# A change to a kernel

A Trainium2 kernel in raw Bass. Each change is traced through the code before it is run; then its result is given, and at the end why.

## The inputs

From the reference program:

~~~python
D_MODEL = 1024
BATCH = 1
SEQ = 256
DEPTH = 4
N_MIXERS = 3
PLE_DIM = 256
D_FF = 2816
EPS = 1e-6
HG_HEADS = 8
HG_DK = D_MODEL // HG_HEADS
HG_DV = D_MODEL // HG_HEADS
HG_CHUNK = 64
ML_HEADS = 4
ML_DQK = D_MODEL // 2 // ML_HEADS
ML_DV = D_MODEL // ML_HEADS
ML_CHUNK = 64
ML_GATE_CAP = 15.0
SW_HEADS = 16
SW_KV_HEADS = 4
SW_GROUP = SW_HEADS // SW_KV_HEADS
SW_HD = 64
WINDOW = 128
SW_BLOCK = 128
N_A = (DEPTH + 2) // 3
N_B = (DEPTH + 1) // 3
N_C = DEPTH // 3
DEPTH_2 = 1
HEAD_DIM = 64
BRANCH_WIDTH = D_MODEL // 2
A_GROUPS = ((128, 1), (512, 4), (2048, 16))
A_HEADS = BRANCH_WIDTH // HEAD_DIM
B_HEADS = BRANCH_WIDTH // HEAD_DIM
B_KV_HEADS = B_HEADS // 4
M_HEADS = 4
M_HEAD_DIM = BRANCH_WIDTH // M_HEADS
N_MEM = 256
GRID_W = 64
ROPE_THETA = 10000.0
Q_BLOCK = 128
NORM_EPS = 1e-6
NEG_INF = -1e30
N_BRANCHES = 3
A_QKV = 3 * len(A_GROUPS) * A_HEADS * HEAD_DIM
B_Q = B_HEADS * HEAD_DIM
B_KV = B_KV_HEADS * HEAD_DIM
M_Q = M_HEADS * M_HEAD_DIM
def setup_inputs(seed=0):
    out = dict(first_inputs(seed))
    for name, value in second_inputs(seed + 1).items():
        if name != "x":
            out[name + "_2"] = value
    return out
def setup_inputs(seed=0):
    import zlib
    import numpy as np
    out = dict(_drawn_inputs(seed))
    spreads = {}
    factors = {'hg_g_norm': 3.362,
     'ml_norm': 6.156,
     'sw_q_norm': 8.0,
     'sw_k_norm': 8.0,
     'sw_sinks': 117.573,
     'b_merge_2': 3.172,
     'q_norm_2': 3.883,
     'k_norm_2': 14.668,
     'g_mem_2': 9.524,
     'w_br_a_2': 3.67,
     'g_post_2': 5.481}
    for name, (base, spread) in spreads.items():
        noise = np.random.default_rng([zlib.crc32(name.encode()), seed]).standard_normal(out[name].shape)
        drawn = base * np.exp(spread * noise) if base else spread * noise
        out[name] = __import__('jax').numpy.asarray(drawn.astype(out[name].dtype))
    for name, factor in factors.items():
        out[name] = (out[name] * factor).astype(out[name].dtype)
    return out
~~~

## The kernel

This version passes the check below. Parts that the changes do not touch are left out, as marked.

~~~python
from contextlib import ExitStack
import numpy as np
import concourse.bass as bass
from concourse import mybir
F32 = mybir.dt.float32
F32R = mybir.dt.float32r
U8 = mybir.dt.uint8
ALU = mybir.AluOpType
ACT = mybir.ActivationFunctionType
AX_X = mybir.AxisListType.X
P = 128
T = 256
TB = T // P
D_MODEL = 1024
KC = D_MODEL // P
# ... lines 16 to 36 left out
UNIT = 2048
RAW = 4
SPLIT = 3
BANKS = 4
# ... lines 41 to 134 left out
    for half in range(2):
        for part in range(3):
# ... lines 137 to 257 left out
def build(nc, phases, x_t, p_t, mem_t, weights, smalls_d, post_rows, c_common, c_levels, c_swa, c_second, out):
    begin = starts(phases)
    NU = begin[-1]["units"]
    with ExitStack() as ctx:
# ... lines 262 to 282 left out
        S = sb("scratch", [P, 18176])
        ps = ctx.enter_context(nc.psum_tensor("ps", [P, 8, 512], F32))
# ... lines 285 to 299 left out
        weights_split = sem("weights_split")
        weights_used = sem("weights_used")
        bank_read = sem("bank_read")
# ... lines 303 to 325 left out
        mo_ready = sem("mo_ready")
# ... lines 327 to 335 left out
        def rcols(i):
            return sum(k not in ("ffn", "ple") for k, _ in phases[:i])
# ... lines 338 to 340 left out
        def bank(e, ring=BANKS):
            return ps[:, e % ring, :]
        def pair_of(e, ring=BANKS):
# ... lines 344 to 390 left out
        HG_SQ, HG_RS, HG_GATE = chunks(5 * UNIT, KC), chunks(4 * UNIT, KC), chunks(0, KC)
# ... lines 392 to 469 left out
        def dilated_groups(half):
            out = []
            QA, KA, VA = SE_A[half]
            for hp in range(2):
                for n in range(TB):
                    g = dict(slots=2, width=512, k0=0, scale=HD ** -0.5, scores=[], values=[], masked=True, hp=hp, n=n)
                    own_block = slice(n * P, (n + 1) * P)
                    for a, col, keys in ((0, 0, slice(0, T)), (1, 256, own_block), (2, 384, own_block)):
# ... lines 478 to 497 left out
        for i, (kind, _) in enumerate(phases):
            names = {"hg": "lbdiff lbexp sig forget qsilu qk diag level masked copied o sq sums logs rs gate prod",
                     "ml": "wif gates lin soft row cols ucol bcast arg exp scores w num den guard gexp nrm h sq sums rs done gate prod",
                     "sw": "sq sums rs qk",
                     "second": "xfinal memhi memready memsq memsum memsums memrs memcols sq sums rs x rot swapped roped gate gated mhi mlo merge merged high low post fsq fin frs block turned vturn"
# ... lines 503 to 513 left out
        def _(sp):
# ... lines 515 to 523 left out
            with sp.Fori(1, rounds) as it:
                for i in range(RAW):
                    sp.wait_ge(weights_split, RAW * it + (i + 1 - RAW))
                    sp.dma_start(raw[:, i, :], weights[RAW * it + i]).then_inc(raw_full[i], 16)
            for n in range(rounds * RAW, NU):
                sp.wait_ge(weights_split, n + 1 - RAW)
                sp.dma_start(raw[:, n % RAW, :], weights[n]).then_inc(raw_full[n % RAW], 16)
            for u in range(4):
                sp.wait_ge(out_ready, u + 1)
                cols = slice(256 * u, 256 * (u + 1))
# ... lines 534 to 536 left out
        def _(pool):
            def swap_halves(i):
                e0 = at(i, "banks")
                for r in range(12):
                    u = 9 + 9 * (r // 6) + r % 6
                    pool.wait_ge(bank_read, e0 + u + 5)
# ... lines 543 to 552 left out
            for i, (kind, layer) in enumerate(phases):
# ... lines 554 to 567 left out
        def _(pe):
            def passes(w, a, k, wc, ac, w_first):
                for wp, ap in ((w_hi, a[0]), (w_lo, a[0]), (w_hi, a[1])):
                    weight = wp[:, w, wc]
                    act = ap[:, k, ac]
                    yield (weight, act) if w_first else (act, weight)
            def project(n, e, a, operand_ready=None, by=1, ring=BANKS, besides={}, order=range(KC)):
                pe.wait_ge(weights_split, n + 1)
                pe.wait_ge(bank_read, e + 1 + BANKS - ring)
                for place, k in enumerate(order):
                    if place in besides:
                        besides[place]()
                    if operand_ready:
                        pe.wait_ge(operand_ready[0], operand_ready[1] + place // by + 1)
                    for half in range(2):
                        wc = slice(k * 256 + half * P, k * 256 + (half + 1) * P)
                        for j, (l, r) in enumerate(passes(n % SPLIT, a, k, wc, slice(0, T), True)):
                            last = nc.tensor.matmul(bank(e, ring)[:, half * T:(half + 1) * T], l, r,
                                                    start=(place == 0 and j == 0 and half == 0),
                                                    stop=(place == KC - 1 and j == 2), skip_group_check=True)
                last.then_inc(weights_used, 1)
            def project_tokens(n, e, a, ring=BANKS, besides={}, operand_ready=None, second_bank=None, first_block=None):
                pe.wait_ge(weights_split, n + 1)
                pe.wait_ge(bank_read, e + 1 + BANKS - ring)
                for b in range(TB):
                    for k in range(KC):
                        if k % 2 == 0 and 4 * b + k // 2 in besides:
                            besides[4 * b + k // 2]()
                        if operand_ready and b == 0:
                            pe.wait_ge(operand_ready, k // 2 + 1)
                        wc = slice(k * 256, (k + 1) * 256)
                        for j, (l, r) in enumerate(passes(n % SPLIT, a, k, wc, slice(b * P, (b + 1) * P), False)):
                            o = bank(e, ring) if b == 0 or second_bank is None else ps[:, second_bank, :]
# ... lines 601 to 604 left out
                last.then_inc(weights_used, 1)
            def rows(n, a, slot, first, last_unit, cleared=None):
                pe.wait_ge(weights_split, n + 1)
                for c in range(KC):
                    if cleared and c % 2 == 0:
                        pe.wait_ge(cleared[0], cleared[1] + cleared[2] * (c // 2))
                    for k in range(2):
                        wc = slice(k * D_MODEL + c * P, k * D_MODEL + (c + 1) * P)
                        for j, (l, r) in enumerate(passes(n % SPLIT, a, slot + k, wc, slice(0, T), True)):
                            last = nc.tensor.matmul(ps[:, 4 + c // 2, (c % 2) * T:(c % 2 + 1) * T], l, r,
                                                    start=(first and k == 0 and j == 0 and c % 2 == 0),
                                                    stop=(last_unit and k == 1 and j == 2), skip_group_check=True)
                last.then_inc(weights_used, 1)
            def norm_sums(i):
                if i == 0:
                    pe.wait_ge(consts_loaded, 16)
                if phases[i][0] == "ple":
                    pe.wait_ge(bank_read, at(i, "banks") + 4)
# ... lines 623 to 638 left out
            def ffn(i):
                n0, e0, h0 = at(i, "units"), at(i, "banks"), at(i, "hidden")
                x0 = KC * i
                def up(j, operand_ready=None, parts=False):
                    w, e = (n0 + j) % SPLIT, e0 + j
                    pe.wait_ge(*((first_split, 1) if parts else (weights_split, n0 + j + 1)))
                    pe.wait_ge(bank_read, e + 1)
                    for k in range(KC):
                        if parts and k == KC // 2:
                            pe.wait_ge(weights_split, n0 + j + 1)
                        if operand_ready:
                            pe.wait_ge(operand_ready, x0 + k + 1)
                        for half in range(2):
                            wc = slice(k * 256 + half * P, k * 256 + (half + 1) * P)
                            o = ps[:, up_bank(i, j) + half, :]
                            nc.tensor.matmul(o, w_hi[:, w, wc], both(XG[2][:, k]), start=(k == 0), stop=False,
                                             skip_group_check=True)
                            last = nc.tensor.matmul(o[:, T:2 * T], w_lo[:, w, wc], XG[0][:, k, :], start=False,
                                                    stop=(k == KC - 1), skip_group_check=True)
                    last.then_inc(weights_used, 1)
                def last_up(c):
                    return max(j for j in range(HCH) if acc_bank(i, c) // 2 == up_bank(i, j) // 2)
                def into(c, w, wc, j, start, folded):
                    o = ps[:, acc_bank(i, c), :]
                    a = hidden_parts(i, j)
                    if not folded:
                        nc.tensor.matmul(o, w_hi[:, w, wc], both(a), start=start, stop=False, skip_group_check=True)
                        return nc.tensor.matmul(o[:, T:2 * T], w_lo[:, w, wc], a[:, 0], start=False, stop=True,
                                                skip_group_check=True)
                    nc.tensor.matmul(o[:, 0:T], w_hi[:, w, wc], a[:, 0], start=False, stop=False, skip_group_check=True)
                    nc.tensor.matmul(o[:, 0:T], w_lo[:, w, wc], a[:, 0], start=False, stop=False, skip_group_check=True)
                    return nc.tensor.matmul(o[:, 0:T], w_hi[:, w, wc], a[:, 1], start=False, stop=True,
                                            skip_group_check=True)
                def first_down():
                    n = n0 + HCH
                    pe.wait_ge(weights_split, n + 1)
                    pe.wait_ge(hidden_ready, h0 + 2)
                    for c in sorted(range(KC), key=last_up):
                        pe.wait_ge(bank_read, e0 + last_up(c) + 5)
                        for k in range(2):
                            wc = slice(k * D_MODEL + c * P, k * D_MODEL + (c + 1) * P)
                            last = into(c, n % SPLIT, wc, k, start=(k == 0), folded=False)
                    last.then_inc(weights_used, 1)
                def down(d):
# ... lines 683 to 685 left out
                    pe.wait_ge(weights_split, n + 1)
# ... lines 687 to 689 left out
                    for c in range(c0 // P, c0 // P + 4):
                        for k in range(4):
                            wc = slice(k * 512 + c % 4 * P, k * 512 + (c % 4 + 1) * P)
                            last = into(c, n % SPLIT, wc, r0 // P + k, start=False, folded=folded)
                        if d == STEPS - 1 and c == 1:
                            last.then_inc(acc_ready, 1)
                    last.then_inc(weights_used, 1)
# ... lines 697 to 706 left out
            def ple(i):
                n0, e0, x0 = at(i, "units"), at(i, "banks"), KC * i
                pe.wait_ge(p_ready, at(i, "ple") + 1)
                rows(n0, MO, 4, True, True, cleared=(x_updated, x0 + 1, 1))
                pe.wait_ge(x_updated, x0 + KC - 1)
                project(n0 + 1, e0, XG, (xg_ready, x0), besides={6: lambda: norm_sums(i)}, order=arrival(i))
                project(n0 + 2, e0 + 1, XG)
                project(n0 + 3, e0 + 2, XG)
                pe.wait_ge(rstd_ready, i + 1)
                if phases[i + 1:i + 2] == [("second", 0)]:
                    pe.wait_ge(own[i + 1]["memrs"], 1)
                project(n0 + 4, e0 + 3, XG)
            def mixer_head(i):
                n0, e0 = at(i, "units"), at(i, "banks")
                project(n0, e0, XG, (xg_ready, KC * i), order=arrival(i))
                project(n0 + 1, e0 + 1, XG)
                norm_sums(i)
                project(n0 + 2, e0 + 2, XG)
                token_columns(i)
                project(n0 + 3, e0 + 3, XG)
# ... lines 727 to 732 stand in the diff
                mixer_head(i)
                for u in range(4, 8):
                    project(n0 + u, e0 + u, XG)
                def diagonal():
                    pe.wait_ge(bank_read, e0 + 8 + 4)
                    pe.wait_ge(m["forget"], 4)
                    pe.wait_ge(m["qsilu"], 4)
                    for g in range(16):
                        h, b = g // 2, g % 2
                        last = nc.tensor.matmul(ps[:, 2 + g // 4, (g % 4) * P:(g % 4 + 1) * P],
                                                HG_K[:, h, b * P:(b + 1) * P], HG_Q[:, h, b * P:(b + 1) * P],
                                                start=True, stop=True)
                    last.then_inc(m["diag"], 1)
                def level(l):
# ... lines 747 to 751 left out
                    for half in range(2):
                        pe.wait_ge(m["qk"], 2 * l + half + 1)
                        for g in range(8):
                            at_ = (8 * half + g) * P
                            queries = P if w == HD else HD
                            for t in range(P // queries):
                                own_half = slice(at_ + t * HD, at_ + t * HD + queries)
# ... lines 759 to 774 left out
                def outputs():
                    pe.wait_ge(bank_read, e0 + 12 + 4)
# ... lines 777 to 786 left out
                def square_sums(p):
                    if p >= 2:
                        pe.wait_ge(m["logs"], p - 1)
# ... lines 790 to 792 left out
                                                start=True, stop=True)
                    last.then_inc(m["sums"], 1)
                def both_sums(p):
                    square_sums(p)
                    square_sums(p + 1)
                project_tokens(n0 + 8, e0 + 8, XG, ring=2)
                diagonal()
                level(0)
                project_tokens(n0 + 9, e0 + 9, XG, ring=2)
                level(1)
                project_tokens(n0 + 10, e0 + 10, XG, ring=2, besides={4: lambda: level(2)})
                project_tokens(n0 + 11, e0 + 11, XG, ring=2, besides={2: lambda: level(3)})
# ... lines 805 to 815 stand in the diff
                mixer_head(i)
                pe.wait_ge(m["wif"], 1)
                for k in range(KC):
                    last = nc.tensor.matmul(ps[0:GATES, 4, 0:T], tiny[:, 4 * k:4 * k + GATES], x[:, k, :],
                                            start=(k == 0), stop=(k == KC - 1))
                last.then_inc(m["gates"], 1)
                for u in range(4, 8):
                    project_tokens(n0 + u, e0 + u, XG)
                pe.wait_ge(m["row"], 1)
                for b in range(TB):
                    last = nc.tensor.matmul(ps[:, 4, 4 * b:4 * b + 4], ML_ROWS[0:4, 4, b * P:(b + 1) * P],
                                            ident[0:4, 0:4], start=True, stop=True)
# ... lines 828 to 832 left out
                pe.wait_ge(bank_read, e0 + 8 + 4)
# ... lines 834 to 843 left out
                for h in range(ML_HEADS):
                    pe.wait_ge(m["w"], h + 1)
                    w0, w1 = ML_W[:, h, 0:T], ML_W[:, h, T:T + P]
                    for d in range(2):
                        v = ML_V[:, :, h * ML_DV + d * P:h * ML_DV + (d + 1) * P]
                        nc.tensor.matmul(ps[:, h, d * T:(d + 1) * T], v[:, 0], w0, start=True, stop=False,
                                         skip_group_check=True)
                        last = nc.tensor.matmul(ps[:, h, d * T + P:(d + 1) * T], v[:, 1], w1, start=False, stop=True,
                                                skip_group_check=True)
                    last.then_inc(m["num"], 1)
                    o = ps[:, 4 + h // 2, (h % 2) * T:(h % 2 + 1) * T]
                    nc.tensor.matmul(o, ones, w0, start=True, stop=False, skip_group_check=True)
                    nc.tensor.matmul(o[:, P:T], ones, w1, start=False, stop=True,
                                     skip_group_check=True).then_inc(m["den"], 1)
# ... lines 858 to 866 left out
                for u in range(8, 12):
                    project(n0 + u, e0 + u, XG)
                w_out(i, n0 + 12, e0 + 12)
            def group_steps(g0, groups):
                def scores(g):
# ... lines 872 to 874 left out
                    if "ready" in groups[g]:
                        pe.wait_ge(*groups[g]["ready"])
# ... lines 877 to 888 left out
                def values(g):
# ... lines 890 to 895 left out
                    for j in range(blocks):
                        for r, col, vs in heads:
                            v, block_ = vs[j]
                            last = nc.tensor.matmul(ps[r, 7, col:col + P], v, SE_PT[:, block_ * P:(block_ + 1) * P],
                                                    start=(j == 0 and col == 0), stop=(j == blocks - 1), skip_group_check=True)
                    last.then_inc(att["out"], 1)
                return scores, turn, values
            def attention(g0, groups, bufs):
                PR, PT = bufs
                def scores(g):
# ... lines 906 to 909 left out
                    if "ready" in groups[g]:
                        pe.wait_ge(*groups[g]["ready"])
# ... lines 912 to 915 left out
                def turn(g):
                    G = groups[g]
# ... lines 918 to 925 left out
                def values(g):
# ... lines 927 to 929 left out
                    for r, col, vs in groups[g]["values"]:
                        for j, (v, block_) in enumerate(vs):
# ... lines 932 to 936 left out
            def sw(i):
# ... lines 938 to 947 left out
                project(n0 + 4, e0 + 4, XG)
                groups = quad_groups(SW_QK, SW_QK[:, 8:10], SW_V, 4, True)
                for G in groups:
                    G["ready"] = (m["qk"], 2 + G["quad"])
                scores, turn, values = attention(att_before(i), groups, ATT_SW)
                def first_scores():
                    pe.wait_ge(m["rs"], 4)
                    scores(0)
                    sums(4)
                pe.wait_ge(bank_read, e0 + 4 + 4)
                project_tokens(n0 + 5, e0 + 5, XG, besides={5: first_scores, 6: lambda: scores(1)})
                pe.wait_ge(bank_read, e0 + 6 + 4)
# ... lines 960 to 965 left out
                project(n0 + 6, e0 + 6, MO, (mo_ready, 4 * rcols(i)), by=2,
                        besides={1: lambda: turn(7), 3: lambda: values(6), 4: lambda: values(7)})
                for u in range(1, 4):
                    project(n0 + 6 + u, e0 + 6 + u, MO)
# ... lines 970 to 972 left out
            def second(i):
                m = own[i]
                n0, e0 = at(i, "units"), at(i, "banks")
                project(n0, e0, MO, (m["memready"], 0))
                project(n0 + 1, e0 + 1, MO, besides={4: lambda: norm_sums(i)})
# ... lines 978 to 982 left out
                project_tokens(n0 + 2, e0 + 2, MO)
                token_columns(i)
                project_tokens(n0 + 3, e0 + 3, MO)
                project(n0 + 4, e0 + 4, XG, (xg_ready, KC * i))
                project(n0 + 5, e0 + 5, XG)
                project(n0 + 6, e0 + 6, XG)
# ... lines 989 to 1004 left out
                project(n0 + 7, e0 + 7, XG, besides={3: b_sums})
                project(n0 + 8, e0 + 8, XG)
                pe.wait_ge(bank_read, e0 + 9 + 4)
                first = memory_and_b()
                for G in first[2:]:
                    G["ready"] = (m["roped"], 3)
                for half in range(2):
# ... lines 1012 to 1017 left out
                    for u in range(9):
                        n, e = n0 + u0 + u, e0 + u0 + u
                        if u < 6:
                            project(n, e, XG, ring=2, besides={2: b_rotations} if u + half == 0 else {})
                        else:
                            project_tokens(n, e, XG, ring=2)
# ... lines 1024 to 1030 left out
                for u in range(6):
                    project(n0 + 27 + u, e0 + 27 + u, XG, ring=2)
# ... lines 1033 to 1036 left out
                pe.wait_ge(bank_read, e0 + 33 + 4)
                n, e = n0 + 33, e0 + 33
                for br in range(3):
                    pe.wait_ge(m["mlo"], br + 1)
                    rows(n, MO, 4 * (br % 2), True, False, cleared=(m["merged"], 4 * br - 3, 1) if br else None)
                    rows(n + 1, MO, 4 * (br % 2) + 2, False, True)
                    for u in range(4):
                        project(n + 2 + u, e + u, XG)
                    n, e = n + 6, e + 4
                for u in range(3):
                    project_tokens(n + u, e + u, MO, operand_ready=m["low"] if u == 0 else None)
                pe.wait_ge(bank_read, e + 5)
                project_tokens(n + 3, e + 3, MO, second_bank=e % BANKS, first_block=m["block"])
                for u in range(4):
                    pe.wait_ge(m["merged"], 9 + u)
                    for c in (2 * u, 2 * u + 1):
                        for r in range(RES):
                            cols = slice(r // 2 * T + c % 2 * P, r // 2 * T + (c % 2 + 1) * P)
# ... lines 1055 to 1057 left out
            for i, (kind, _) in enumerate(phases):
                XG, MO = operands(i)
                {"ffn": ffn, "ple": ple, "hg": hg, "ml": ml, "sw": sw, "second": second}[kind](i)
        @block.scalar
        def _(act):
            def high(m):
                if m >= NU:
                    return
                act.wait_ge(raw_full[m % RAW], 16 * (m // RAW + 1))
                if m >= SPLIT:
                    act.wait_ge(weights_used, m + 1 - SPLIT)
                nc.scalar.copy(w_hi[:, m % SPLIT, :], raw[:, m % RAW, :]).then_inc(weights_hi, 1)
            def norm(i, early, besides=None):
# ... lines 1071 to 1075 left out
                high(early)
                if besides:
                    besides()
# ... lines 1079 to 1083 left out
                nc.scalar.activation(rstd[:], rstd[:], ACT.Exp, scale=-0.5).then_inc(rstd_ready, 1)
            chain = [0]
            def link(ins):
                chain[0] += 1
                ins.then_inc(act_chain, 1)
                act.wait_ge(act_chain, chain[0])
            def ffn(i):
                n0, e0, h0 = at(i, "units"), at(i, "banks"), at(i, "hidden")
                def small(j):
                    act.wait_ge(weights_used, n0 + j + 1)
                    act.wait_ge(bank_read, e0 + j + 4)
# ... lines 1095 to 1099 left out
                for j in range(HCH):
                    if j > 1:
                        small(j)
                    if j:
                        high(n0 + j + SPLIT)
# ... lines 1105 to 1109 left out
                for d in range(STEPS):
                    high(n0 + HCH + d + SPLIT)
# ... lines 1112 to 1117 left out
            def ple(i):
# ... lines 1119 to 1125 left out
                if to_second:
                    nc.scalar.activation(SE_RMEM, SE_RMEM, ACT.Exp, scale=-0.5).then_inc(own[i + 1]["memrs"], 1)
                for u in range(4):
                    if u < 3:
                        high(n0 + 1 + u + SPLIT)
                    act.wait_ge(bank_read, e0 + u + 5)
                    pair = PLE_T[:, 2 * u:2 * u + 2]
                    nc.scalar.activation(pair, pair, ACT.Sigmoid).then_inc(ple_gate, 1)
                    if u == 3:
                        high(n0 + 1 + u + SPLIT)
            def gates_out(i, m, unit, e, value, func):
                for u in range(4):
                    if u < 3:
                        high(unit + u + SPLIT)
                    act.wait_ge(bank_read, e + u + 5)
# ... lines 1141 to 1144 left out
                    if u == 3:
                        high(unit + u + SPLIT)
                for u in range(4, 8):
                    high(unit + u + SPLIT)
            def hg(i):
                m = own[i]
                n0, e0 = at(i, "units"), at(i, "banks")
                if phases[i][1] > 0:
                    act.wait_ge(m["lbdiff"], 1)
                    nc.scalar.activation(tiny[:, 16:48], tiny[:, 16:48], ACT.Exp).then_inc(m["lbexp"], 1)
                norm(i, n0 + SPLIT)
                for u in range(4):
                    act.wait_ge(bank_read, e0 + u + 5)
# ... lines 1158 to 1160 left out
                    if u:
                        high(n0 + u + SPLIT)
                for u in range(4, 8):
                    high(n0 + u + SPLIT)
                    act.wait_ge(bank_read, e0 + u + 5)
                    q = HG_Q[:, 2 * (u - 4):2 * (u - 4) + 2]
                    nc.scalar.activation(q, q, ACT.Silu).then_inc(m["qsilu"], 1)
                for u in range(8, 12):
                    high(n0 + u + SPLIT)
                def copy_rectangles(l):
                    w = LEVELS[l]
                    act.wait_ge(m["masked"], 1 + MASKED)
                    act.wait_ge(m["level"], 2 * l + 2)
                    A = ps[:, level_bank(l):level_bank(l) + 2, :].rearrange("p b (g t) -> p (b g) t", t=HD)
                    for n in range(P // (2 * w)):
                        s = slice(2 * w * n, 2 * w * n + w)
                        ins = nc.scalar.copy(HG_AT[s, :, s.stop:s.stop + w], A[s, :, n * w:(n + 1) * w])
                    ins.then_inc(m["copied"], 1)
                def gate(u):
# ... lines 1180 to 1195 stand in the diff
                copy_rectangles(4)
                copy_rectangles(5)
                gate(0)
                high(n0 + 12 + SPLIT)
                copy_rectangles(6)
                l = len(LEVELS)
                act.wait_ge(m["level"], 2 * l + 2)
                nc.scalar.copy(HG_OFF[:, :, :].rearrange("p h t -> p (h t)"),
                               ps[:, level_bank(l):level_bank(l) + 2, :].rearrange("p b t -> p (b t)")).then_inc(m["copied"], 1)
                gate(1)
                high(n0 + 13 + SPLIT)
                for p in range(4):
# ... lines 1208 to 1220 stand in the diff
                    high(n0 + u + SPLIT)
            def ml(i):
                m = own[i]
                n0, e0 = at(i, "units"), at(i, "banks")
                norm(i, n0 + SPLIT)
                for u in range(1, 8):
                    high(n0 + u + SPLIT)
                    if u == 4:
                        g, f, sp = ML_ROWS[0:4, 0:2], ML_ROWS[0:4, 1], ML_ROWS[0:4, 2]
                        act.wait_ge(m["lin"], 1)
                        link(nc.scalar.activation(g, g, ACT.Tanh, scale=1.0 / GATE_CAP))
                        link(nc.scalar.activation(sp, f, ACT.Exp, scale=-GATE_CAP))
                        nc.scalar.activation(sp, sp, ACT.Ln, bias=ones[0:4, 0:1]).then_inc(m["soft"], 1)
                for h in range(ML_HEADS):
                    act.wait_ge(m["arg"], h + 1)
                    nc.scalar.activation(ML_W[:, h], ML_W[:, h], ACT.Exp).then_inc(m["exp"], 1)
                act.wait_ge(m["guard"], 1)
                nc.scalar.activation(ML_GUARD.rearrange("p c t -> p (c t)"),
                                     ps[:, 6:8, :].rearrange("p b t -> p (b t)"), ACT.Exp).then_inc(m["gexp"], 1)
# ... lines 1240 to 1248 left out
                for p in range(2):
                    r = ML_GUARD[:, 2 * p:2 * p + 2]
                    nc.scalar.activation(r, r, ACT.Exp, scale=-0.5).then_inc(m["rs"], 1)
                gates_out(i, m, n0 + 8, e0 + 8, ML_T, ACT.Sigmoid)
            def group_steps(g0, groups):
                def exps(g):
                    if g >= len(groups):
                        return
                    G = groups[g]
# ... lines 1258 to 1261 left out
                    for s in range(G["slots"]):
                        part = slice(s * G["width"], (s + 1) * G["width"])
                        p = SE_P[:, part]
                        last = nc.scalar.activation(p, p if "masked" in G else scores[:, part], ACT.Exp, bias=t[:, 4 + s:5 + s],
# ... lines 1266 to 1274 left out
            def attention(g0, groups, bufs):
                PR, PT = bufs
                def exps(g):
                    if g >= len(groups):
                        return
                    G = groups[g]
                    t = tiny[:, 32 * (g % 3):32 * (g % 3) + 32]
                    act.wait_ge(att["bias"], g0 + g + 1)
                    nc.scalar.activation(t[:, 12:16], t[:, 12:16], ACT.Exp, scale=G["scale"])
                    for s in range(G["slots"]):
                        p = PR[g % len(PR)][:, s * G["width"] + G["k0"]:(s + 1) * G["width"]]
                        last = nc.scalar.activation(p, p, ACT.Exp, bias=t[:, 4 + s:5 + s], scale=G["scale"],
                                                    accum_out=t[:, 8 + s:9 + s])
                    last.then_inc(att["exp"], 1)
                def copies(g):
                    G = groups[g]
# ... lines 1291 to 1300 left out
            def sw(i):
# ... lines 1302 to 1304 left out
                def square(p):
                    act.wait_ge(bank_read, e0 + p + 5)
# ... lines 1307 to 1309 left out
                def roots(p0, p1):
                    for p in range(p0, p1):
                        act.wait_ge(m["sums"], p + 1)
                        ins = nc.scalar.activation(
                            SW_SQ[:, 2 * (p % 4):2 * (p % 4) + 2].rearrange("p c t -> p (c t)"), ps[:, 4 + p % 4, :],
                            ACT.Ln, bias=EPSB, scale=1.0 / HD)
                    link(ins)
                    for p in range(p0, p1):
                        r = SW_SQ[:, 2 * (p % 4):2 * (p % 4) + 2]
                        nc.scalar.activation(r, r, ACT.Exp, scale=-0.5).then_inc(m["rs"], 1)
# ... lines 1320 to 1322 left out
                for p in range(4):
                    square(p)
                    if p:
                        high(n0 + p + SPLIT)
                roots(0, 4)
                square(4)
                roots(4, 5)
# ... lines 1330 to 1337 left out
                high(n0 + 4 + SPLIT)
                copies(7)
                operand(3)
                high(n0 + 5 + SPLIT)
                for u in range(4):
                    high(n0 + 6 + u + SPLIT)
            def second(i):
# ... lines 1345 to 1347 left out
                for u in range(1, 4):
                    high(n0 + u + SPLIT)
                for p in range(3):
                    act.wait_ge(bank_read, e0 + 4 + p + 5)
                    n = SE_B[p].shape[1]
                    nc.scalar.activation(SE_SQ[:, 2 * p:2 * p + n], SE_B[p], ACT.Square).then_inc(m["sq"], 1)
                    high(n0 + 4 + p + SPLIT)
# ... lines 1355 to 1360 left out
                for p in range(3):
                    r = SE_SQ[:, 2 * p:2 * p + SE_B[p].shape[1]]
                    nc.scalar.activation(r, r, ACT.Exp, scale=-0.5).then_inc(m["rs"], 1)
                high(n0 + 7 + SPLIT)
                high(n0 + 8 + SPLIT)
                for half in range(2):
# ... lines 1367 to 1369 left out
                    for u in range(9):
                        high(n0 + 9 + 9 * half + u + SPLIT)
# ... lines 1372 to 1376 left out
                def fill(br):
                    if br == 2:
                        act.wait_ge(weights_used, n0 + 35)
# ... lines 1380 to 1382 left out
                for u in range(6):
                    high(n0 + 27 + u + SPLIT)
                    act.wait_ge(bank_read, e0 + 27 + u + 5)
# ... lines 1386 to 1392 left out
                for br in range(3):
                    high(n + SPLIT)
                    high(n + 1 + SPLIT)
                    if br == 1:
                        fill(2)
                    for u in range(4):
                        act.wait_ge(bank_read, e + u + 5)
# ... lines 1400 to 1405 left out
                        if not last:
                            high(n + 2 + u + SPLIT)
                        if br == 2:
                            act.wait_ge(m["merged"], 8 + u + 1)
                            nc.scalar.copy(mo_hi[:, 2 * u:2 * u + 2],
                                           SE_MERGED[:, 2 * u:2 * u + 2]).then_inc(m["high"], 1)
                        if last:
                            high(n + 2 + u + SPLIT)
# ... lines 1414 to 1418 left out
                for u in range(3):
                    act.wait_ge(weights_used, n + u + 1)
                    square(u, 0, (e + u) % BANKS)
                    square(u, 1, (e + u) % BANKS).then_inc(m["fsq"], 1)
                    high(n + u + SPLIT)
                act.wait_ge(m["block"], 1)
                square(3, 0, (e + 3) % BANKS).then_inc(m["fsq"], 1)
                act.wait_ge(weights_used, n + 4)
# ... lines 1427 to 1436 left out
            for i in range(1, SPLIT):
                high(i)
            for i, (kind, _) in enumerate(phases):
# ... lines 1440 to 1442 left out
        def _(dve):
            chain = [0]
            def link(ins):
                chain[0] += 1
                ins.then_inc(dve_chain, 1)
                dve.wait_ge(dve_chain, chain[0])
            V = nc.vector
            def low(m):
                if m >= NU:
                    return
                dve.wait_ge(weights_hi, m + 1)
                V.tensor_tensor(w_lo[:, m % SPLIT, :], raw[:, m % RAW, :], w_hi[:, m % SPLIT, :].bitcast(F32),
                                ALU.subtract).then_inc(weights_split, 1)
            def row(v, n):
                return v.unsqueeze(1).broadcast_to([P, n, T])
            def pair(e, fixed=False):
                return (ps[:, e, :] if fixed else bank(e)).rearrange("p (c t) -> p c t", c=2)
# ... lines 1460 to 1463 left out
            def norm(i, early, besides=None):
# ... lines 1465 to 1467 left out
                if besides:
                    besides()
# ... lines 1470 to 1496 left out
            def scale(n, e, dst, ring=BANKS):
                dve.wait_ge(weights_used, n + 1)
                V.tensor_tensor(dst, pair(e % ring, True), row(rstd[:], 2), ALU.mult).then_inc(bank_read, 1)
            def scale_tokens(n, e, dst, col, ring=BANKS):
                dve.wait_ge(weights_used, n + 1)
# ... lines 1502 to 1504 left out
                ins.then_inc(bank_read, 1)
            def columns(i):
                dve.wait_ge(rcol_sums, rcols(i) + 1)
                link(V.tensor_copy(rcol[:, 0:2], norm_bank(i)[:, 256:258]))
            def ffn(i):
                n0, e0, h0 = at(i, "units"), at(i, "banks"), at(i, "hidden")
                def fold(j):
                    dve.wait_ge(small_parts, h0 + j + 1)
                    V.tensor_tensor(FFN_T[j % 2], up_pair(i, j)[:, :, 0:T], FFN_SMALL, ALU.add).then_inc(bank_read, 1)
                def scaled(j):
                    dve.wait_ge(bank_read, e0 + j + 5)
# ... lines 1516 to 1547 left out
                def add(u, part):
                    two = x[:, 2 * u:2 * u + 2]
                    return V.scalar_tensor_tensor(two, acc_pair(i, u, part), 0.5, two, ALU.mult, ALU.add)
                def fold_small(u):
                    dve.wait_ge(weights_used, n0 + HCH + STEPS - 3 + (u == 0))
# ... lines 1553 to 1559 left out
                for place, u in enumerate(LATE):
                    if u == 0:
                        dve.wait_ge(acc_ready, at(i, "acc") + 1)
                    else:
                        dve.wait_ge(weights_used, n0 + HCH + STEPS - (u != 1))
# ... lines 1565 to 1599 left out
            def memory_operand(i, c0, n):
                ready = own[i + 1]
                if c0 == 0:
                    dve.wait_ge(p_loaded, 16 * (at(i, "ple") + 2))
                    dve.wait_ge(weights_used, at(i, "units") + 1)
                for c in range(c0, c0 + n):
                    V.tensor_scalar(mo_hi[:, c], SE_MEM[:, c], gain(S_GMEM, c), None, ALU.mult).then_inc(ready["memhi"], 1)
                for c in range(c0, c0 + n):
                    dve.wait_ge(ready["memhi"], c + 1)
                    V.scalar_tensor_tensor(mo_lo[:, c], SE_MEM[:, c], gain(S_GMEM, c), mo_hi[:, c].bitcast(F32),
                                           ALU.mult, ALU.subtract).then_inc(ready["memready"], 1)
            def tail(i, m, unit, e, gate, value):
                def low_part(u):
                    dve.wait_ge(mo_high, 4 * rcols(i) + u + 1)
                    V.tensor_tensor(mo_lo[:, 2 * u:2 * u + 2], OUT[:, 2 * u:2 * u + 2],
                                    mo_hi[:, 2 * u:2 * u + 2].bitcast(F32), ALU.subtract).then_inc(mo_ready, 1)
# ... lines 1616 to 1627 left out
            def residual(i, unit, e):
                for u in range(4):
                    dve.wait_ge(weights_used, unit + u + 1)
                    two = x[:, 2 * u:2 * u + 2]
                    V.tensor_tensor(two, two, pair(e + u), ALU.add).then_inc(bank_read, 1)
                    dve.wait_ge(bank_read, e + u + 5)
                    next_operand(i, 2 * u, 2)
                    low(unit + u + SPLIT)
            def lower_bounds(i, layer):
# ... lines 1637 to 1650 left out
                part = e[:, KC:KC * (layer + 1)]
                V.tensor_reduce(tiny[:, 64:72], part.rearrange(by_depth, c=KC), AX_X, ALU.add)
# ... lines 1653 to 1661 left out
            def hg(i):
# ... lines 1663 to 1666 left out
                for u in range(4):
                    if u == 2:
                        columns(i)
                    two = slice(2 * u, 2 * u + 2)
# ... lines 1671 to 1689 left out
                def grow(l):
                    w = LEVELS[l]
                    for half in range(2):
                        part = slice(1024 * half, 1024 * (half + 1))
                        t = HG_TOTAL[l][:, 1024 // w * half:1024 // w * (half + 1)].rearrange("p (n a) -> p n a", a=2)
                        q, k = upper(HG_PQ[:, part], w), lower(HG_SUFFIX[:, part], w)
# ... lines 1696 to 1711 left out
                def normalise(p):
                    two = slice(2 * p, 2 * p + 2)
                    dve.wait_ge(m["rs"], p + 1)
                    g = S_HGN + phases[i][1] // 3
                    return V.scalar_tensor_tensor(OUT[:, two], pair(4 + p, True), smalls[:, g:g + 1], HG_RS[:, two],
                                                  ALU.mult, ALU.mult)
                def multiply_gate(p):
                    two = slice(2 * p, 2 * p + 2)
                    dve.wait_ge(m["gate"], p + 1)
                    V.tensor_tensor(OUT[:, two], OUT[:, two], HG_GATE[:, two], ALU.mult).then_inc(m["prod"], 1)
                def low_part(u):
                    dve.wait_ge(mo_high, 4 * rcols(i) + u + 1)
                    V.tensor_tensor(mo_lo[:, 2 * u:2 * u + 2], OUT[:, 2 * u:2 * u + 2],
                                    mo_hi[:, 2 * u:2 * u + 2].bitcast(F32), ALU.subtract).then_inc(mo_ready, 1)
                def tokens(u):
                    scale_tokens(n0 + u, e0 + u, HG_V[:, :, 256 * (u - 8):256 * (u - 7)], 0, ring=2)
                def gate(u):
                    scale(n0 + 12 + u, e0 + 12 + u, HG_GATE[:, 2 * u:2 * u + 2], ring=2)
# ... lines 1730 to 1762 left out
                grow(4)
                grow(5)
                gate(0)
                low(n0 + 12 + SPLIT)
                grow(6)
                gate(1)
                low(n0 + 13 + SPLIT)
                gate(2)
                link(normalise(0))
                multiply_gate(0)
                link(normalise(1))
# ... lines 1774 to 1787 stand in the diff
                m = own[i]
                n0, e0 = at(i, "units"), at(i, "banks")
                g = next_gain(i)
                V.tensor_tensor(tiny[:, 0:64].rearrange("p (j k g) -> p j k g", j=2, g=4),
                                smalls[:, S_WIF:S_WIF + 64].rearrange("p (k j g) -> p j k g", j=2, g=4),
                                smalls[:, g:g + KC].unsqueeze(1).unsqueeze(3).broadcast_to([P, 2, KC, 4]),
                                ALU.mult).then_inc(m["wif"], 1)
                norm(i, n0 + SPLIT)
                R = [ML_ROWS[0:4, j] for j in range(8)]
                one_row = ones[0:4, 0:1].broadcast_to([4, T])
                for u in range(8):
# ... lines 1799 to 1807 left out
                    if u == 3:
                        dve.wait_ge(m["gates"], 1)
                        for j in range(2):
                            rows_j = slice(32 * j, 32 * j + 4)
# ... lines 1812 to 1843 left out
                for p in range(2):
                    two = slice(2 * p, 2 * p + 2)
# ... lines 1846 to 1849 left out
                for c in range(KC):
                    dve.wait_ge(m["rs"], c // 4 + 1)
# ... lines 1852 to 1872 left out
                    V.tensor_scalar(t[:, 4:4 + n], t[:, 0:n], -G["scale"], None, ALU.mult).then_inc(att["bias"], 1)
# ... lines 1874 to 1891 left out
            def attention(g0, groups, bufs, out, bias=None, sinks=False):
                PR = bufs[0]
                def logits(g):
                    if g >= len(groups):
                        return
                    G = groups[g]
# ... lines 1898 to 1915 left out
                        link(V.scalar_tensor_tensor(mx, sink, 1.0 / G["scale"], mx, ALU.mult, ALU.max))
                        V.scalar_tensor_tensor(sx, sink, 1.0 / G["scale"], mx, ALU.mult, ALU.subtract)
                    V.tensor_scalar(t[:, 4:4 + n], t[:, 0:n], -G["scale"], None, ALU.mult).then_inc(att["bias"], 1)
                def probs(g):
                    G = groups[g]
# ... lines 1921 to 1935 left out
            def normalise(dst, g, roots, count):
                for c in range(dst.shape[1]):
                    ins = V.scalar_tensor_tensor(dst[:, c], dst[:, c], g, roots[:, c], ALU.mult, ALU.mult)
                ins.then_inc(count, 1)
            def sw(i):
# ... lines 1941 to 1949 left out
                def roots(p):
                    dve.wait_ge(m["rs"], p + 1)
                    normalise(sw_pair(p), gain(S_SWN, int(p == 0)), SW_SQ[:, 2 * (p % 4):2 * (p % 4) + 2],
                              m["qk"])
                scale(n0 + 4, e0 + 4, sw_pair(4))
                for p in range(4):
                    roots(p)
# ... lines 1957 to 1963 left out
                logits, probs, take = attention(
                    att_before(i), quad_groups(SW_QK, SW_QK[:, 8:10], SW_V, 4, True), ATT_SW,
                    lambda G: (SW_O[:, 2 * G["quad"]:2 * G["quad"] + 2, G["n"] * P:(G["n"] + 1) * P], slice(0, P), 2),
                    bias=alibi, sinks=True)
                def low_part(u):
                    dve.wait_ge(mo_high, 4 * rcols(i) + u + 1)
                    V.tensor_tensor(mo_lo[:, 2 * u:2 * u + 2], SW_O[:, 2 * u:2 * u + 2],
                                    mo_hi[:, 2 * u:2 * u + 2].bitcast(F32), ALU.subtract).then_inc(mo_ready, 1)
# ... lines 1972 to 1975 left out
                roots(4)
# ... lines 1977 to 1991 left out
            def second(i):
# ... lines 1993 to 2000 left out
                for u in range(2):
                    dve.wait_ge(weights_used, n0 + u + 1)
                    V.tensor_tensor(SE_KM[:, 2 * u:2 * u + 2], pair(e0 + u), row(SE_RMEM, 2), ALU.mult).then_inc(bank_read, 1)
# ... lines 2004 to 2013 left out
                for p, dst in enumerate((SE_B[0], SE_B[1], SE_KVB)):
# ... lines 2015 to 2019 left out
                for p in range(3):
                    dve.wait_ge(m["rs"], p + 1)
                    normalise(SE_B[p], gain(S_BN, p // 2), SE_SQ[:, 2 * p:2 * p + SE_B[p].shape[1]], m["x"])
# ... lines 2023 to 2102 left out
                for br in range(3):
# ... lines 2104 to 2107 left out
                    for u in range(4):
# ... lines 2109 to 2119 left out
                        if br == 2:
                            dve.wait_ge(m["high"], u + 1)
# ... lines 2122 to 2127 left out
                for u in range(3):
                    cols = slice(256 * u, 256 * (u + 1))
                    dve.wait_ge(m["fsq"], u + 1)
                    V.tensor_tensor(SE_Y[:, :, cols], pair(e + u), SE_POST[:, cols].unsqueeze(1).broadcast_to([P, TB, T]),
                                    ALU.mult).then_inc(bank_read, 1)
# ... lines 2133 to 2137 left out
                V.tensor_tensor(SE_Y[:, 1, 768:1024], pair(e)[:, 1], SE_POST[:, 768:1024], ALU.mult).then_inc(bank_read, 1)
                dve.wait_ge(m["frs"], 1)
                link(V.reciprocal(SE_YR, SE_YR))
                dve.wait_ge(bank_read, e + 3 + 5)
# ... lines 2142 to 2148 left out
            V.memset(rcol[:], 0.0).then_inc(bank_read, 4)
# ... lines 2150 to 2156 left out
            V.tensor_tensor(w_lo[:, 0, half:], raw[:, 0, half:], w_hi[:, 0, half:].bitcast(F32),
                            ALU.subtract).then_inc(weights_split, 1)
# ... lines 2159 to 2185 left out
~~~

## The check

Each version is built for the chip and then run in the instruction-level simulator with its race detector on. The run must end, and the outputs must be finite and agree with the reference within bounds. A version can fail by a data race, a semaphore race, a deadlock, NaN or inf, wrong values, a read of memory that it has not written, or a refusal by the build. The simulator fills memory that was never written with NaN and refuses most reads of bytes that still belong to an earlier tile.

## Change 1, to the kernel above

~~~diff
--- before.py
+++ after.py
@@ -727,6 +727,26 @@
             def w_out(i, n, e):
                 for u in range(4):
                     project(n + u, e + u, MO, (mo_ready, 4 * rcols(i)) if u == 0 else None, by=2)
+            def w_out_by_halves(i, n, e):
+                ready = 4 * rcols(i)
+                for part in range(2):
+                    for u in range(2):
+                        if part == 0:
+                            pe.wait_ge(weights_split, n + u + 1)
+                            pe.wait_ge(bank_read, e + u + 3)
+                        for k in range(4 * part, 4 * part + 4):
+                            if u == 0:
+                                pe.wait_ge(mo_ready, ready + k // 2 + 1)
+                            for half in range(2):
+                                wc = slice(k * 256 + half * P, k * 256 + (half + 1) * P)
+                                for j, (l, r) in enumerate(passes((n + u) % SPLIT, MO, k, wc, slice(0, T), True)):
+                                    last = nc.tensor.matmul(bank(e + u)[:, half * T:(half + 1) * T], l, r,
+                                                            start=(k == 0 and j == 0 and half == 0),
+                                                            stop=(k == KC - 1 and j == 2), skip_group_check=True)
+                        if part == 1:
+                            last.then_inc(weights_used, 1)
+                for u in range(2, 4):
+                    project(n + u, e + u, MO)
             def hg(i):
                 m = own[i]
                 n0, e0 = at(i, "units"), at(i, "banks")
@@ -805,11 +825,11 @@
                 level(4)
                 project(n0 + 12, e0 + 12, XG, ring=2, besides={4: lambda: level(5)})
                 project(n0 + 13, e0 + 13, XG, ring=2, besides={2: lambda: level(6), 6: across})
-                project(n0 + 14, e0 + 14, XG, ring=2, besides={2: outputs, 6: lambda: both_sums(0)})
-                project(n0 + 15, e0 + 15, XG, ring=2, besides={0: lambda: both_sums(2)})
+                project(n0 + 14, e0 + 14, XG, ring=2,
+                        besides={2: outputs, 3: lambda: both_sums(0), 6: lambda: both_sums(2)})
+                project(n0 + 15, e0 + 15, XG, ring=2)
                 pe.wait_ge(m["logs"], 4)
-                pe.wait_ge(bank_read, e0 + 15 + 4)
-                w_out(i, n0 + 16, e0 + 16)
+                w_out_by_halves(i, n0 + 16, e0 + 16)
             def ml(i):
                 m = own[i]
                 n0, e0 = at(i, "units"), at(i, "banks")
@@ -1180,16 +1200,16 @@
                     act.wait_ge(bank_read, e0 + 12 + u + 5)
                     pair = HG_GATE[:, 2 * u:2 * u + 2]
                     nc.scalar.activation(pair, pair, ACT.Silu).then_inc(m["gate"], 1)
-                def roots():
+                def logs():
                     for p in range(4):
                         act.wait_ge(m["sums"], p + 1)
                         ins = nc.scalar.activation(HG_RS[:, 2 * p:2 * p + 2].rearrange("p c t -> p (c t)"),
                                                    ps[:, 2 + p % 2, :], ACT.Ln, bias=EPSB, scale=1.0 / P)
                         ins.then_inc(m["logs"], 1)
-                    for p in range(4):
-                        act.wait_ge(m["logs"], p + 1)
-                        r = HG_RS[:, 2 * p:2 * p + 2]
-                        nc.scalar.activation(r, r, ACT.Exp, scale=-0.5).then_inc(m["rs"], 1)
+                def root(p):
+                    act.wait_ge(m["logs"], p + 1)
+                    r = HG_RS[:, 2 * p:2 * p + 2]
+                    nc.scalar.activation(r, r, ACT.Exp, scale=-0.5).then_inc(m["rs"], 1)
                 def operand(u):
                     act.wait_ge(m["prod"], u + 1)
                     nc.scalar.copy(mo_hi[:, 2 * u:2 * u + 2], OUT[:, 2 * u:2 * u + 2]).then_inc(mo_high, 1)
@@ -1208,13 +1228,17 @@
                     act.wait_ge(m["o"], p + 1)
                     nc.scalar.activation(HG_SQ[:, 2 * p:2 * p + 2].rearrange("p c t -> p (c t)"), ps[:, 4 + p, :],
                                          ACT.Square).then_inc(m["sq"], 1)
-                roots()
+                logs()
+                root(0)
+                root(1)
+                high(n0 + 14 + SPLIT)
                 operand(0)
                 operand(1)
+                root(2)
+                root(3)
                 gate(2)
                 gate(3)
                 operand(2)
-                high(n0 + 14 + SPLIT)
                 operand(3)
                 high(n0 + 15 + SPLIT)
                 for u in range(16, 20):
@@ -1774,14 +1798,14 @@
                 multiply_gate(1)
                 low_part(0)
                 low_part(1)
+                low(n0 + 14 + SPLIT)
                 gate(3)
-                link(normalise(2))
+                normalise(2)
+                link(normalise(3))
                 multiply_gate(2)
-                link(normalise(3))
+                multiply_gate(3)
                 low_part(2)
-                multiply_gate(3)
                 low_part(3)
-                low(n0 + 14 + SPLIT)
                 low(n0 + 15 + SPLIT)
                 residual(i, n0 + 16, e0 + 16)
             def ml(i):
~~~

### Trace

**Step 1. The diff, hunk by hunk.**
- PE, new `w_out_by_halves(i, n, e)`: reads `MO` and weight slots `(n+u) % SPLIT`, writes `bank(e + u)`, waits on `weights_split`, `bank_read`, `mo_ready`, increments `weights_used`.
- PE `hg`: `both_sums(0)` moves from place 6 to place 3 of unit n0+14, and `both_sums(2)` from place 0 of unit n0+15 to place 6 of unit n0+14. They use `HG_SQ`, banks 2 and 3, and `m["sums"]`. The wait `bank_read >= e0+19` and the call `w_out` go.
- ACT: `roots()` becomes `logs()` plus `root(p)`, on `HG_RS`, `m["logs"]`, `m["rs"]`.
- ACT order: `high(n0+14+SPLIT)` goes before `operand(0)`, and `root(2)`, `root(3)` after `operand(1)`.
- DVE order: `low(n0+14+SPLIT)` goes before `gate(3)`. `normalise(2)` loses its own link, and `multiply_gate(3)` moves ahead of `low_part(2)`.

**Step 2. Are the PSUM banks of the new output units free?** `V.memset(...).then_inc(bank_read, 4)` makes `bank_read >= e+5` mean that unit e is read. Units e0+14 and e0+15 use `e % 2`. The new waits are `e+u+3` with e = e0+16, so u=0 waits for e0+19 (unit 14 read) and u=1 for e0+20 (unit 15 read). The printed lines do not fix e0 mod 4, so each case is tried:
- 0: units 16 and 17 go to banks 0 and 1, last used by 14 and 15. Both are read.
- 1: banks 1 and 2. Unit 14 was in bank 1, and bank 2 held sums.
- 2: banks 2 and 3, only sums.
- 3: banks 3 and 0. Unit 15 was in bank 0, and e0+20 covers it.

Units 18 and 19 call `project`, which follows the e0+20 wait on the same queue. Banks 2 and 3 are covered by the retained `pe.wait_ge(m["logs"], 4)`. While DVE's `gate(3)` reads the bank of unit 15, PE may write that of unit 16, which has the other parity. No collision follows.

**Step 3. Does splitting a group over two visits keep the sum?** u=0, part 0: k=0, half=0, j=0 has `start`, clearing that bank's bits. Half 1 then finds them clear and overwrites. k=1..3 accumulate. u=1 does the same in another bank. The Trainium skill's PSUM page limits the clearing to the one bank containing the output, so u=1's start leaves u=0's bits set. Part 1 has k=4..7, no start, and ends with `stop` at k=7, j=2. All eight chunks and three passes are present, in the old order per element.

**Step 4. Are operands and weights ready, and held long enough?** With R = 4*rcols(i), u=0 waits for `mo_ready` R+1 at k=0,1 and R+2 at k=2,3, then R+3 and R+4 in part 1. u=1 comes after these on the same queue. `mo_ready` is raised by `low_part`, which waited for `mo_high`, so both halves of chunk pair k//2 exist. Part 0 waits for `weights_split` n0+17 and n0+18. Both slots stay held, as `weights_used` becomes n0+17 and n0+18 only in part 1. `high(n0+19)` waits for `weights_used` n0+17, and `high(n0+20)` for n0+18. Neither overwrites a slot early.

**Step 5. Can the moved sums stall unit n0+14?** Place 2 runs `outputs`. Place 3 needs the squares. ACT squares p after `m["o"] >= p+1`, behind `gate(1)` (`bank_read` e0+18, unit 13) and `high(n0+16)` (`weights_used` n0+14, unit 13). None needs unit 14. Place 6 runs p=2, waiting for logs 1, and p=3, for logs 2. `logs()` at p=0 needs sums 1 and at p=1 sums 2, both issued at place 3. It then needs sums 3 and 4 from place 6. The cycle does not form. The sums' start flags touch banks 2 and 3, while unit 14 accumulates in bank 0 or 1. The wait on `m["sq"]` is in lines left out, and `square_sums` itself is unchanged.

**Step 6. Does an earlier sum overwrite unread level data in banks 2 and 3?** ACT's last level copies come before its squares. The skill calls ACT's queue strict FIFO, and each p's sums consume a square written after those copies. `level_bank` is left out, but on ACT the copies precede the squares for any value of it.

**Step 7. ACT and DVE order, as a deadlock test.** After `logs()`, ACT issues roots 0 and 1 (each waiting for its own logs count), then `high(n0+17)`, which needs `weights_used` n0+15, the end of unit 14. `operand(0)` needs prod 1. DVE has done `gate(2)` (`weights_used` n0+15), `normalise(0)` (rs 1) and `multiply_gate(0)` (gate 1, already given). `operand(1)` follows likewise from rs 2 and gate 2. DVE `low_part(0)` and `low_part(1)` wait for these operands. `low(n0+17)` needs `weights_hi` n0+18, given by the earlier high. `gate(3)` needs `weights_used` n0+16, the end of unit 15, whose waits are `weights_split` n0+16 and `bank_read` e0+18, both met.

PE then stands at u=1 waiting for e0+20, which `gate(3)` gives. ACT roots 2 and 3 need only logs. `gate(2)` needs e0+19 and `gate(3)` e0+20. DVE's `multiply_gate(2)` and `multiply_gate(3)` then pass, `operand(2)` and `operand(3)` follow with prod 3 and 4, then `low_part(2)` and `low_part(3)`. ACT `high(n0+18)` needs `weights_used` n0+16, already there. DVE `low(n0+18)` follows, and `residual` u=0 waits for n0+17, which PE gives after R+4. Every wait is met.

**Step 8. Is `multiply_gate(2)` ordered after the unlinked `normalise(2)`?** The skill warns that DVE's drain does not make a same-engine read-after-write safe. Here `link(normalise(3))` stands between, and its `dve.wait_ge(dve_chain, ...)` holds the queue until `normalise(3)` completes. VectorE is strict FIFO by the skill, so `normalise(2)`, issued before it, is complete too. `multiply_gate(3)` reads the linked result directly. `low_part(2)` and `low_part(3)` read `OUT` after `mo_high`, which followed `m["prod"]` from the multiplications. The order is kept.

**Step 9. Remaining shared state.** Highs run 16, 17, 18 and lows 16, 17, 18 above n0, so the counters keep their meaning. `low(n0+17)` writes slot (n0+14)%3, whose reader finished before `high(n0+17)`. `root(p)` reads `HG_RS` after its Ln count. `normalise` reads banks 4 to 7 after rs, hence after all squares, and PE writes none of them in this span. No semaphore gains an incrementing engine. `logs` and `root` are new local names, and every printed call has a definition.

**Step 10. Weighing.** No fault is found. The riskiest new access is u=1 of part 0 writing the bank that unit e0+15 may hold before `mo_ready` is complete. `pe.wait_ge(bank_read, e + u + 3)`, equal to e0+20, closes it. The unlinked `normalise(2)` is second and rests on the following link. What stays uncertain lies in left-out lines. The forecast is a pass.

Verdict before the run: it passes the check (chance of passing: 89 in 100).

### Result

The version passed the check. It also gave the right result on a Trainium2 chip.

## Why change 1 passed

A near version failed with a data race:

~~~text
PsumBankConflict: PSUM bank conflict (core 0): PE WRITE(ps) and the earlier DVE READ(ps) both use PSUM bank 1, partitions 0-31, and nothing orders them: the earlier instruction is DVE instruction #1705 and engine PE is only synchronized with DVE instructions through #1704.
Prior Instruction I-24503 : DVE TensorTensor wait:S[weights_used]>=308 out=[dt.float32@scratch_set+1536:[[18176, 128], [1, 512]]] in=[dt.float32@ps_set+512:[[4096, 128], [1, 512]], dt.float32@rstd_set:[[256, 128], [0, 2], [1, 256]]] op=AluOpType.mult  update:S[bank_read]++1
[cut]
~~~

From that version to this one:

~~~diff
--- before.py
+++ after.py
@@ -734,5 +734,5 @@
                         if part == 0:
                             pe.wait_ge(weights_split, n + u + 1)
-                            pe.wait_ge(bank_read, e + u + 1)
+                            pe.wait_ge(bank_read, e + u + 3)
                         for k in range(4 * part, 4 * part + 4):
                             if u == 0:
@@ -830,5 +830,4 @@
                 project(n0 + 15, e0 + 15, XG, ring=2)
                 pe.wait_ge(m["logs"], 4)
-                pe.wait_ge(bank_read, e0 + 15 + 4)
                 w_out_by_halves(i, n0 + 16, e0 + 16)
             def ml(i):
~~~

The easiest place to break is `w_out_by_halves`, where u=1 starts before u=0 has finished. The removed `w_out` ran unit 17 only after all of unit 16, whose last `mo_ready` wait DVE meets after `gate(3)`. Now u=1 needs only `mo_ready` R+2 (R is `4 * rcols(i)`), which DVE gives before `gate(3)`.

The line that keeps it right is `pe.wait_ge(bank_read, e + u + 3)`. With e = e0+16 it asks for e0+19 at u=0 (unit 14 read) and e0+20 at u=1 (unit 15 read).

The near version asked for `e + u + 1`, so e0+17 and e0+18, plus `pe.wait_ge(bank_read, e0 + 15 + 4)`, which is e0+19. Nothing ahead of the matmuls of u=1 waited for e0+20. Its message shows this. The DVE instruction writes `scratch_set+1536`, which is chunk 6 of `HG_GATE`, from `ps_set+512`, bank 1. That is `gate(3)`, instruction #1705, while PE is ordered only through #1704. The message prints no PE instruction. Bank 1 for unit 15 makes e0 even, so the writer is likely u=1, with e0 a multiple of 4. For the other even case, u=3 would write bank 1, but `project` already waits for e0+20.

The deciding rule is the PSUM page's: two engines may not touch one bank and quadrant together. The message confirms that the checker enforces it.

The trace in hindsight. The forecast was right, and step 2 decided it: e0+19 and e0+20 cover the last readers of banks 0 and 1 for every e0 mod 4. Recounting the semaphore values of steps 4, 5 and 7 gives the same numbers. 

Step 8 leans on FIFO order for `normalise(2)`. On the chip it is also supported by the Vector page's measurement that one intervening DVE op, or a semaphore wait, removes the stale read; both stand there. Steps 5 and 6 rest partly on left-out lines (`m["sq"]`, `level_bank`). The pass settles these for the simulator, and the chip gave the right result in its run.

To carry over. When interleaved output groups let a later unit start before an earlier one ends, recompute the bank-read count for each unit against the last reader of its own bank, including a change from a ring of 2 to a ring of 4.
